# A change to a kernel

A Trainium2 kernel in raw Bass. Each change is traced through the code before it is run; then its result is given, and at the end why.

## The inputs

From the reference program:

~~~python
D_MODEL = 2048
BATCH = 1
SEQ = 256
DEPTH = 2
N_EVEN = (DEPTH + 1) // 2
N_ODD = DEPTH // 2
Q_BLOCK = 128
EPS = 1e-6
NEG_INF = -1e30
NSA_HEADS = 8
NSA_KV_HEADS = 2
NSA_GROUP = NSA_HEADS // NSA_KV_HEADS
NSA_HEAD_DIM = 128
CMP_LEN = 32
CMP_STRIDE = 16
CMP_HIDDEN = 256
SLC_LEN = 64
SLC_TOPN = 16
WINDOW = 512
MLA_HEADS = 8
MLA_Q_RANK = 512
MLA_KV_RANK = 512
MLA_NOPE = 128
MLA_ROPE = 64
MLA_V = 128
ROPE_THETA = 10000.0
FOX_HEADS = 16
FOX_HEAD_DIM = D_MODEL // FOX_HEADS
REL_BUCKETS = 32
REL_MAX_DIST = 4096
FFN_HIDDEN = ((8 * D_MODEL + 2) // 3 + 255) // 256 * 256
EVEN_SPLITS = (NSA_HEADS * NSA_HEAD_DIM, 3 * 2 * NSA_KV_HEADS * NSA_HEAD_DIM, 3 * NSA_HEADS,
               MLA_Q_RANK, MLA_KV_RANK, MLA_ROPE)
EVEN_IN = sum(EVEN_SPLITS)
EVEN_MIX = NSA_HEADS * NSA_HEAD_DIM + MLA_HEADS * MLA_V
FOX_SPLITS = (D_MODEL, D_MODEL, D_MODEL, FOX_HEADS, D_MODEL)
FOX_IN = sum(FOX_SPLITS)
kernel_name = 'hybrid_nsa_mla_fox_trunk'
~~~

The reference program's inputs, by name, type and shape:

~~~text
x: float32 [1, 256, 2048]
c: float32 [1, 2048]
positions: int32 [1, 256]
rel_bias: float32 [32, 8]
ada_w: float32 [2, 2048, 12288]
ada_b: float32 [2, 12288]
norm_mix: float32 [2, 2048]
norm_ffn: float32 [2, 2048]
ffn_w1: float32 [2, 2048, 5632]
ffn_w3: float32 [2, 2048, 5632]
ffn_w2: float32 [2, 5632, 2048]
even_w_in: float32 [1, 2048, 3672]
even_w_out: float32 [1, 2048, 2048]
nsa_gate_b: float32 [1, 24]
nsa_cmp_pos_k: float32 [1, 32, 128]
nsa_cmp_w1_k: float32 [1, 4096, 256]
nsa_cmp_w2_k: float32 [1, 256, 128]
nsa_cmp_pos_v: float32 [1, 32, 128]
nsa_cmp_w1_v: float32 [1, 4096, 256]
nsa_cmp_w2_v: float32 [1, 256, 128]
mla_q_norm: float32 [1, 512]
mla_w_uq: float32 [1, 512, 1536]
mla_kv_norm: float32 [1, 512]
mla_w_ukv: float32 [1, 512, 2048]
fox_w_in: float32 [1, 2048, 8208]
fox_w_out: float32 [1, 2048, 2048]
fox_f_b: float32 [1, 16]
fox_q_norm: float32 [1, 128]
fox_k_norm: float32 [1, 128]
final_norm: float32 [2048]
~~~

## The kernel

This version passes the check below. Parts that the changes do not touch are left out, as marked.

~~~python
from contextlib import ExitStack
import numpy as np
import concourse.bass as bass
import concourse.mybir as mybir
F32, F32R, BF16, I32 = mybir.dt.float32, mybir.dt.float32r, mybir.dt.bfloat16, mybir.dt.int32
ALU, ACT, AX = mybir.AluOpType, mybir.ActivationFunctionType, mybir.AxisListType
P, T, D, FF = 128, 256, 2048, 5632
KT = D // P
EPS, NEG = 1e-6, -1e30
RING = 4
SH1, SC1, G1, SH2, SC2, G2 = range(6)
N_CMP, CMP_LEN, CMP_STRIDE = 15, 32, 16
NSA_SCALE, MLA_SCALE, FOX_SCALE = 128 ** -0.5, 192 ** -0.5, 128 ** -0.5
# ... lines 14 to 23 left out
C_ID, C_UT, C_ONE, C_NEG, C_THR, C_INV, C_CM, C_CN = 0, 128, 256, 384, 512, 513, 545, 575
C_ALL = 605
V_C, V_MIX, V_FFN, V_QN, V_KVN, V_FQ, V_FK, V_PK = 0, 16, 48, 80, 84, 88, 89, 90
V_PV, V_ADA = 122, 154
# ... lines 28 to 37 left out
    for tb in range(2):
# ... lines 39 to 43 left out
    def __init__(self, kind, s, n, w_before, a_before, src=None, nk=0, cols=0, kt0=0):
        self.kind, self.s, self.n, self.w_before, self.a_before = kind, s, n, w_before, a_before
        self.src, self.nk, self.cols, self.kt0 = src, nk, cols, kt0
# ... lines 47 to 50 left out
        self.name, self.i, self.units, self.buf, self.before = name, i, units, buf, before
        self.w = [u for u in units if u.kind == "w"]
        self.key = (name, i)
class Signal:
    def __init__(self, sem, known):
        self.sem, self.known, self.noted, self.value = sem, known, {}, 0
    def tick(self, ins, key, by=1):
        ins.then_inc(self.sem, by)
        self.value += by
        self.noted[key] = self.value
# ... lines 61 to 65 left out
class Plan:
    def __init__(self):
        self.s = self.w = self.a = self.r = 0
        self.last = [None, None]
# ... lines 70 to 78 left out
    def chunk(self, name, i, weights, ada=0, buf=None):
        units, done = [], 0
        for j, (src, nk, cols, kt0) in enumerate(weights):
# ... lines 82 to 85 left out
        buf = i % 2 if buf is None else buf
        c = Chunk(name, i, units, buf, self.last[buf])
        self.last[buf] = c.key
# ... lines 89 to 93 left out
        self.layer, self.first, self.n, self.ada = layer, first, n, ada
        self.key = ("up", layer, part)
        self.na = 4 if ada else 0
        self.s0, self.w0, self.a0, self.before = plan.s, plan.w, plan.a, list(plan.last)
# ... lines 98 to 109 left out
        plan.last = [self.key + ("gate",), self.key + ("up",)]
    def at(self, kind, j):
        return self.pattern.index((kind, j))
class Machine:
    def __init__(self, nc, t, ctx, known):
# ... lines 115 to 129 left out
        self.WHI = sb("WHI", [P, 2, 2048], F32R)
        self.WLO = sb("WLO", [P, 2, 2048], F32R)
# ... lines 132 to 143 left out
        (self.BIAS, self.NV), (self.MV,), (self.QT_F,), (self.ACC2,) = overlay(
            [("BIAS", [P, 8, 384], F32), ("NV", [P, 2, 2, 256], F32)],
            [("MV", [P, 2, 8, P], F32)],
            [("QT_F", [P, 16, T], F32)],
            [("ACC2", [P, D], F32)])
# ... lines 149 to 151 left out
        self.TF = sb("TF", [P, 4, T])
        self.L = sb("L", [P, 2, 2, 384])
        self.PT = sb("PT", [P, 2, 2, 384])
        self.CON = sb("CON", [P, C_ALL])
        self.IDB = sb("IDB", [P, P], BF16)
        self.NEGB = sb("NEGB", [P, P], BF16)
# ... lines 158 to 162 left out
        self.GATES = sb("GATES", [P, 2, 24])
        self.GB = sb("GB", [P, 24])
        self.FB = sb("FB", [P, 16])
        self.ANG = sb("ANG", [P, 4, 32])
        (self.KRR, self.KRO, self.COS, self.SIN), (self.Z, self.CUM) = overlay(
            [("KRR", [P, 2, 64], F32), ("KRO", [P, 2, 64], F32), ("COS", [P, 2, 32], F32), ("SIN", [P, 2, 32], F32)],
            [("Z", [P, 4, 2, 16], F32), ("CUM", [P, 2, 16], F32)])
        self.PI = sb("PI", [P, 2], I32)
        self.PF = sb("PF", [P, 2])
        self.SS = sb("SS", [P, 8])
        self.RS = sb("RS", [P, 4, 8])
        self.MX, self.NM, self.SM, self.RC = (sb(n, [P, 2, 4]) for n in ("MX", "NM", "SM", "RC"))
        self.MC = sb("MC", [P, 16])
# ... lines 176 to 182 stand in the diff
        self.VROWS = [self.TF[:, 2 * (i // 2):2 * (i // 2) + 1, P * (i % 2):P * (i % 2) + P].rearrange("p a b -> p (a b)") for i in range(4)]
        self.OH = [s[:].rearrange("p a b -> p (a b)").bitcast(BF16)[:, 0:2048].rearrange("p (i t) -> p i t", t=P)
                   for s in (self.ST, self.S2)]
        self.PS = ctx.enter_context(nc.psum_tensor("PS", [P, 8, 512], F32))
        self.ID, self.UT, self.ONE = (self.CON[:, c:c + P] for c in (C_ID, C_UT, C_ONE))
# ... lines 188 to 194 left out
    def acc(self, buf):
        return self.PS[:, 2 * buf:2 * buf + 2, :]
    def tps(self, k):
        return self.PS[:, 4 + 2 * k:6 + 2 * k, :].rearrange("p a (b t) -> p (a b) t", t=T)
    def adder(self, vec):
        return self.ACC2 if vec == ADA_APART else self.ACC
    def make_plan(self, t):
        plan = self.plan = Plan()
        def rows(w, cols, n, per=4, tiles=KT):
# ... lines 204 to 207 left out
        self.even_in = [plan.chunk("even_in", i, rows(win, 512 * i + (24 if i > 4 else 0), 512), 2) for i in range(7)]
# ... lines 209 to 232 left out
        self.fox_at = {kp: s for s, kp in enumerate(self.fox_kind)}
# ... lines 234 to 237 left out
        during = {("fox", 4): 0, ("fox", 5): 1, ("fox", 7): 2, ("fox", 8): 3, ("fox", 10): 4, ("fox", 11): 5, ("fox_g", 0): 6, ("fox_g", 1): 7}
# ... lines 239 to 241 left out
        self.pairs = [(n, h) for n in ("sel", "win", "mla") for h in (0, 2, 4, 6)] + [("fox", h) for h in range(0, 16, 2)]
        self.finish_at = {("down00", 0): (0, G2), ("down01", 0): (1, SC1), ("down02", 0): (1, SH1), ("fox_g", 1): (1, G1), ("down10", 0): (1, G2)}
        self.finish_norm = {1: (0, SC2), 2: (1, SH2), 3: (1, SC2)}
        order = [("norm", 0, g) for g in range(4)] + [("even_in", i) for i in range(7)] + [("cmp", 0), ("cmp", 1)]
        order += [("mla", i) for i in range(6)] + [("rope", i) for i in range(3)] + [("mla", 6), ("mla", 7)] + [("even_o", g) for g in range(4)]
        for layer in range(2):
            order += [("norm", 2 * layer + 1, g) for g in range(4)]
            for k in range(3):
                order += [("up", layer, k), ("up", layer, k, "last")]
            if layer == 0:
                order += [("norm", 2, g) for g in range(4)] + [("fox", s) for s, (kind, _) in enumerate(self.fox_kind) if kind in "qk"]
                order += [("fox_g", i) for i in range(4)]
        self.before_batch = dict(zip(order[1:], order[:-1]))
# ... lines 255 to 261 stand in the diff
            return ("heads_kept", key)
        if name == "fox":
            return ({"q": "st_ready", "k": "st_ready", "v": "heads_kept", "f": "fz_ready"}[self.fox_kind[i][0]], key)
        if name == "fox_g":
            return ("og_ready", key)
        if name == "cmp":
            return ("st_copied", key)
# ... lines 269 to 271 left out
    def staged_by(self, key):
        return "st_copied" if key[0] in ("norm", "cmp", "mla") or key in [("even_in", i) for i in range(5)] else "st_ready"
    def t_freed_by(self, key):
        if key[0] in ("norm",) or key in (("even_in", 5), ("even_in", 6)):
            return ("tf_ready", key)
        if key[0] in ("even_o", "up", "fox_g"):
# ... lines 278 to 283 left out
def sync_program(block, nc, t, out, m):
    @block.sync
    def _(sp):
        kinds = m.plan.kinds
        def load(u):
            if u.s >= RING:
                if kinds[u.s - RING] == "r":
                    sp.wait_ge(m["row_used"].sem, (u.s - RING) // 2 + 1)
                elif kinds[u.s - RING] == "w":
                    sp.wait_ge(m["lo_ready"].sem, u.w_before - sum(k == "w" for k in kinds[u.s - RING + 1:u.s]))
                else:
                    sp.wait_ge(m["ada_used"].sem, u.a_before - sum(k == "a" for k in kinds[u.s - RING + 1:u.s]))
            slot, full = u.s % RING, m.raw_full[u.s % RING]
            if u.kind != "w":
                (layer, seg), kt = (u.vec, u.kt) if u.kind == "a" else (ADA_ROW, u.n)
                sp.dma_start(m.RAW[:, slot, :], t["ada_w"][layer][P * kt:P * kt + P, D * seg:D * seg + D]).then_inc(full, 16)
                return
            dst = m.w_view(m.RAW, u).rearrange("p (k n) -> p k n", n=u.cols)
            if isinstance(u.src, tuple):
                sp.dma_start(dst[:, :, 0:24], u.src[0]).then_inc(full, 16)
                m[f"kr_full{slot}"].tick(sp.dma_start(dst[:, :, 24:88], u.src[1]), u.kt0, 16)
            else:
                sp.dma_start(dst, u.src).then_inc(full, 16)
# ... lines 307 to 310 left out
        def load_up(up):
            w1, w3 = t["ffn_w1"][up.layer], t["ffn_w3"][up.layer]
            layer, seg = up.vec or (0, 0)
            with sp.Fori(0, up.n) as i:
                for j, (kind, n) in enumerate(up.pattern):
                    if j < RING:
                        sp.wait_ge(m["lo_ready"].sem, i * 8 + (up.w0 - (RING - 1 - j)))
                    else:
                        held, k = up.pattern[j - RING]
                        if held == "w":
                            sp.wait_ge(m["lo_ready"].sem, i * 8 + (up.w0 + k + 1))
                        else:
                            sp.wait_ge(m["ada_used"].sem, i * 4 + (up.a0 + k + 1))
                    slot = j % RING
                    if kind == "a":
                        src = t["ada_w"][layer][bass.ds(i * (4 * P) + P * n, P), D * seg:D * seg + D]
                        sp.dma_start(m.RAW[:, slot, :], src).then_inc(m.raw_full[slot], 16)
                    else:
                        src = (w1 if n < 4 else w3)[512 * (n % 4):512 * (n % 4) + 512, bass.ds(i * 512 + 512 * up.first, 512)]
                        sp.dma_start(m.RAW[:, slot, :].rearrange("p (k n) -> p k n", n=512),
                                     src.rearrange("(k p) n -> p k n", p=P)).then_inc(m.raw_full[slot], 16)
        m["con_full"].tick(sp.dma_start(m.CON[:], t["const_table"][:, :]), 0, 16)
        for at, src in ((V_C, t["c"].rearrange("a (k p) -> (a k) p", p=P)),
# ... lines 334 to 338 left out
            m["vec_full"].tick(sp.dma_start(m.VROWS[0][at:at + src.shape[0], :], src), "all", 16)
        m["vec_full"].tick(sp.dma_start(m.VROWS[1][0:32, :], t["nsa_cmp_pos_v"][0]), "all", 16)
        for i in range(2):
            m["vec_full"].tick(sp.dma_start(m.VROWS[2 + i][0:96, :], t["ada_b"][i].rearrange("(k p) -> k p", p=P)), "all", 16)
# ... lines 343 to 345 left out
        m["pos_full"].tick(sp.dma_start(m.POST_I, pos[0:1, :].to_broadcast([P, T])), "all", 16)
        m["pos_full"].tick(sp.dma_start(m.PI[:], pos[0].rearrange("(b p) -> p b", p=P), allow_slow_non_contiguous=True), "all", 16)
        for g in range(4):
            m["pos_full"].tick(sp.dma_start(m.RB[32 * g:32 * g + 32, :], t["rel_bias"][:, :]), "all", 16)
        sp.wait_ge(m["zeroed"].sem, m["zeroed"].at("shifted"))
        for g in range(4):
            m["pos_full"].tick(sp.dma_start(m.RBS[32 * g + 1:32 * g + 32, :], t["rel_bias"][0:31, :]), "all", 16)
# ... lines 353 to 359 stand in the diff
        load_chunks(m.cmp_in[:1])
        sp.wait_ge(m["w_used"].sem, m.even_in[-1].w[-1].n + 1)
        for i, n in enumerate(("nsa_cmp_w2_k", "nsa_cmp_w2_v")):
            m["w2c_full"].tick(sp.dma_start(m.W2C[:, i], t[n][0].rearrange("(k p) n -> p k n", p=P)), "all", 16)
        load_chunks(m.cmp_in[1:])
        for u in m.nsa_ada:
# ... lines 366 to 378 left out
        for tb in range(2):
            sp.wait_ge(m["result"].sem, m["result"].at(tb))
            m["stored"].tick(sp.dma_start(out[0, P * tb:P * tb + P, :], m.X[:, tb, :]), "all", 16)
        sp.wait_ge(m["stored"].sem, m["stored"].at("all"))
# ... lines 383 to 396 left out
def scalar_program(block, nc, t, out, m):
    @block.scalar
    def _(act):
        A = nc.scalar.activation
        def wait(name, key):
            act.wait_ge(m[name].sem, m[name].at(key))
        prepared = set()
        def hi(u):
# ... lines 405 to 410 left out
            if u.n >= 2:
                act.wait_ge(m["w_used"].sem, u.n - 1)
            A(m.w_view(m.WHI, u), m.w_view(m.RAW, u), ACT.Copy).then_inc(m["hi_ready"].sem, 1)
# ... lines 414 to 417 left out
        def chunk_done(c):
            act.wait_ge(m["w_used"].sem, c.w[-1].n + 1)
        def split_hi(key, dst, src):
            m["hi_split"].tick(A(dst, src, ACT.Copy), key)
        def run(chunks, first=lambda c: None, second=lambda c: None, then=(), between=lambda c, j: None):
# ... lines 423 to 450 left out
        def squares_after(key):
            def after(c):
# ... lines 453 to 478 left out
        wait("x_full", "all")
# ... lines 480 to 482 left out
        def even_first(c):
            if c.i == 7:
                wait("gates_in", c.key)
# ... lines 486 to 509 left out
        def exps(p):
            b = p % 2
            wait("nm_ready", p)
            for j in range(4):
                h, tb = j // 2, j % 2
                cols = slice(0, 128) if tb == 0 else slice(128, 384)
# ... lines 516 to 531 left out
        def mla_first(c):
# ... lines 533 to 539 left out
            src = m.acc(c.buf)[:, :, 0:n].rearrange("p b (h n) -> p b h n", h=2)[:, :, :, 128:n // 2]
            dst, h = (m.RP, 2 * c.i) if uq else (m.MV, 2 * (c.i - 4))
# ... lines 542 to 551 left out
        def ffn(parts, key, then):
            for k, (up, down) in enumerate(parts):
                following = (parts[k + 1][0].unit0,) if k < 2 else then
                silu, hs = m["silu_done"], m["hi_split"]
                t0, h0, st0 = m["t_done"].at(up.key), m["hi_ready"].sem, m["st_ready"].at(up.key)
                per = len(up.pattern)
                def hi_at(i, j):
                    s = up.at("w", j) if j < 8 else per
                    act.wait_ge(m.raw_full[s % RING], i * (16 * per // RING) + 16 * ((up.s0 + s) // RING + 1))
                    act.wait_ge(m["w_used"].sem, i * 8 + (up.w0 + j - 1))
                    A(m.WHI[:, j % 2, :], m.RAW[:, s % RING, :], ACT.Copy).then_inc(m["hi_ready"].sem, 1)
# ... lines 563 to 566 left out
                with act.Fori(0, up.n) as i:
# ... lines 568 to 570 left out
                    A(m.GHI[:, bass.ds(i * 4, 4), :], m.tps(0), ACT.Copy).then_inc(hs.sem, 1)
                    hi_at(i, 4)
                    hi_at(i, 5)
                    act.wait_ge(m["w_used"].sem, i * 8 + (up.w0 + 4))
                    act.wait_ge(m["st_ready"].sem, i + (st0 + 1))
                    A(m.S2[:], m.acc(0), ACT.Silu).then_inc(silu.sem, 1)
# ... lines 577 to 580 left out
                after = squares_after(key) if up.n == 3 else lambda c: None
                for c in down:
                    prep(c, (0, 1, 2))
                    if c.i == 0:
                        wait("t_done", up.key + ("last",))
                        split_hi(up.key + ("last",), m.GHI[:, 0:4, :], m.tps(0))
                    prep(c, (3,))
                    if c.i:
                        after(down[c.i - 1])
                for u in following:
                    hi(u)
                after(down[3])
        ffn(m.ffns[0], ("norm", 2), m.fox_in[0].w[:2])
        norm(2)
        def fox_first(c):
            chunk_done(c)
            if c.key[0] == "out1":
                return
            if c.key[0] == "fox_g":
                if c.i:
                    wait("st_ready", ("fox_g", c.i - 1))
                m["og_ready"].tick(A(m.S2[:], m.acc(c.buf), ACT.Sigmoid), c.key)
                return
# ... lines 604 to 612 stand in the diff
                if m.before_batch[c.key][0] == "fox":
                    wait("sq_summed", m.before_batch[c.key])
                m["sq_ready"].tick(A(m.S2[:], m.acc(c.buf), ACT.Square), c.key)
                root(c.key, 8)
        x_after = squares_after(("norm", 3))
# ... lines 618 to 624 left out
        def fox_between(c, j):
            if j == 2 and c.key in m.pair_in:
                exps(m.pair_in[c.key])
            if j == 0 and c is not fox_chunks[0]:
# ... lines 629 to 635 left out
def tensor_program(block, nc, t, out, m):
    @block.tensor
    def _(pe):
        mm, turn = nc.tensor.matmul, nc.tensor.transpose
        def wait(name, key):
            pe.wait_ge(m[name].sem, m[name].at(key))
        def product(u_n, nk, cols, stat, dst, first, last, rows=2):
            whi, wlo = (w[:, u_n % 2, 0:nk * cols].rearrange("p (k n) -> p k n", n=cols) for w in (m.WHI, m.WLO))
            for k in range(nk):
                for tb in range(rows):
                    xh, xl = stat(k, tb)
                    mm(dst(tb), xh, whi[:, k, :], start=first and k == 0, stop=False)
                    mm(dst(tb), xh, wlo[:, k, :], start=False, stop=False)
# ... lines 649 to 655 stand in the diff
                wait(*m.freed_by(c.before))
# ... lines 657 to 662 stand in the diff
        def finish(v):
            pe.wait_ge(m["ada_used"].sem, ADA_DONE[v])
            acc = m.adder(v)
            if v[1] in (G1, G2):
                if v == (1, G1):
                    wait("t_read", ("fox", m.fox_at["k", 3]))
                for q in range(4):
                    if q >= 2:
                        wait("row_read", (v, q - 2))
                    m["ada_sum"].tick(mm(m.PS[:, 6 + q % 2, :], m.ONE, acc[:, 512 * q:512 * q + 512], start=True, stop=True), (v, q))
            else:
                bank = m.sum_bank(v)
                for j in range(KT):
                    ins = mm(m.PS[:, bank, j:j + 1], acc[:, P * j:P * j + P], m.ONE[:, 0:1], start=True, stop=True)
                m["ada_sum"].tick(ins, (v, 3))
        def batch(key, blocks, k=0, st=True):
# ... lines 679 to 690 left out
        def staged(key, starts, k=0, tile=None):
# ... lines 692 to 694 left out
        def run(chunks, stat, ready, after=lambda c: None, rows=2, between=lambda c, j: None):
# ... lines 696 to 712 left out
        wait("vec_full", "all")
        for (at, n), rows in zip(((0, V_PV), (V_PV, 32), (V_ADA, 96), (V_ADA + 96, 96)), m.VROWS):
            ins = turn(m.PS[:, 4, at:at + n], rows[0:n, :], m.CON[0:n, C_ID:C_ID + n])
        m["vec_turned"].tick(ins, 0)
        def bias_piece(q):
            wait("oh_ready", q)
            if q >= 2:
                wait("bias_kept", q - 2)
# ... lines 721 to 726 left out
        for k, u in enumerate(m.prologue[1::2]):
            pe.wait_ge(m.raw_full[u.s % RING], 16 * (u.s // RING + 1))
            for q in range(4):
                ins = mm(m.PS[0:1, q, :], m.COND[:, k:k + 1], m.RAW[:, u.s % RING, 512 * q:512 * q + 512], start=k == 0, stop=k == KT - 1)
# ... lines 731 to 734 left out
        for j in range(KT):
            ins = mm(m.PS[:, 4, j:j + 1], m.XT[0:1, j // 2, P * (j % 2):P * (j % 2) + P], m.ONE[0:1, 0:1], start=True, stop=True)
        m["row_turned"].tick(ins, 0)
        finish((0, SH1))
        wait("modulated", 0)
        norm(0)
        def even_after(c):
            if c.i < 7:
# ... lines 743 to 748 stand in the diff
            batch(c.key, [(m.tps(0)[:, j, 0:30], m.ST[0:30, 0, P * j:P * j + P], 30) for j in range(2)])
            wait("t_read", c.key)
            wait("w2c_full", "all")
            if i == 0:
                for k in range(2):
                    ins = mm(m.PS[:, 6, 0:30], m.W2C[:, 0, k, :], m.HCT[:, k, :], start=k == 0, stop=k == 1)
            else:
                wait("kct_ready", 0)
                for g in range(2):
                    for k in range(2):
                        ins = mm(m.PS[0:15, 6, P * g:P * g + P], m.HCT[:, k, 15 * g:15 * g + 15], m.W2C[:, 1, k, :], start=k == 0, stop=k == 1)
            m["cmp_out"].tick(ins, i)
        wait("vcn_ready", 0)
        for tb in range(2):
# ... lines 763 to 767 left out
        for tb in range(2):
# ... lines 769 to 773 left out
        for tb, pt in enumerate((flat(m.TF[:]), flat(m.ST[:]))):
            for h in range(8):
                blk = 2 * h + tb
                ins = mm(m.PS[:, 4 + blk // 4, P * (blk % 4):P * (blk % 4) + P], pt[0:15, P * h:P * h + P], m.VCN[0:15, h // 4, :], start=True, stop=True)
        m["cmp_pv"].tick(ins, 0)
        wait("cmp_o", 0)
        def scores(p):
# ... lines 781 to 783 left out
            for j in range(2):
                h = h0 + j
                bank = m.PS[:, 2 * (p % 2) + j, :]
                for tb in range(2):
                    qs, n, at = slice(P * tb, P * tb + P), P + P * tb, P * tb
                    if name == "mla":
                        q, k = m.QN[:, h, qs], m.KN[:, h, 0:n]
# ... lines 791 to 800 stand in the diff
            if p > 0:
                wait("pt_ready", p - 1)
            for j in range(2):
                for s in range(3):
                    ins = turn(m.PS[:, 4 + j, P * s:P * s + P], m.L[:, p % 2, j, P * s:P * s + P], m.ID)
            m["p_turned"].tick(ins, p)
# ... lines 807 to 855 left out
        def ffn(parts, n_norm):
            for k, (up, down) in enumerate(parts):
# ... lines 858 to 864 left out
                wait("lo_split", ("norm", n_norm, 3))
                td.loop(up.key, up.n)
                with pe.Fori(0, up.n) as i:
                    for j in range(8):
                        buf = j // 4
# ... lines 870 to 874 left out
                        product(j, 4, 512, halves(m.AHI, m.ALO, 4 * (j % 4)), lambda tb: m.acc(buf)[:, tb, :],
                                j % 4 == 0, j % 4 == 3).then_inc(m["w_used"].sem, 1)
                        if j == 1:
                            pe.wait_ge(st.sem, i + (st0 + 1))
                            pe.wait_ge(m["lo_split"].sem, i + lo0)
# ... lines 880 to 883 left out
                for c in down:
                    if c.key in m.finish_at:
                        finish(m.finish_at[c.key])
                    for j, u in enumerate(c.w):
                        if j < up.n - 1:
                            pe.wait_ge(m["lo_split"].sem, lo0 + j + 2)
                        else:
                            wait("lo_split", up.key + ("last",))
# ... lines 892 to 896 left out
        def fox_scores(p):
# ... lines 898 to 900 left out
            for j in range(2):
                h = m.pairs[p][1] + j
                bank = m.PS[:, 4 + j, :]
                for tb in range(2):
                    qs, n, at = slice(P * tb, P * tb + P), P + P * tb, P * tb
                    mm(bank[:, at:at + n], m.QT_F[:, h, qs], m.KT_F[:, h, 0:n], start=True, stop=False)
                    mm(bank[:, at:at + n], m.CON[0:16, C_ID + h:C_ID + h + 1].to_broadcast([16, P]), m.CUMT[:, 0:n], start=False, stop=False)
                    ins = mm(bank[:, at + n - P:at + n], m.IDB[:], m.NEGB[:], start=False, stop=True)
            m["qk_done"].tick(ins, p)
        def fox_values(p):
            wait("pt_ready", p)
            wait("heads_kept", ("fox", m.fox_at["v", (p - 12) // 2]))
            for j in range(2):
                h = m.pairs[p][1] + j
                v = [m.V_F[:, h // 4, s, P * (h % 4):P * (h % 4) + P] for s in range(2)]
                pt = m.PT[:, p % 2, j, :]
                mm(m.PS[:, 4, 256 * j:256 * j + P], pt[:, 0:P], v[0], start=True, stop=True)
                o = m.PS[:, 4, 256 * j + P:256 * j + 256]
# ... lines 919 to 926 stand in the diff
        def cumulate_turned():
            wait("cum_ready", 0)
            for tb in range(2):
                ins = turn(m.PS[0:16, 5, P * tb:P * tb + P], m.CUM[:, tb, :], m.ID)
            m["cumt_done"].tick(ins, 0)
        def fox_after(c):
            if c.key[0] == "fox_g" or c.key[0] == "fox" and m.fox_kind[c.i][0] in "qk":
                if c.key == ("fox_g", 0):
# ... lines 935 to 940 stand in the diff
                cumulate_turned()
            if c.key in m.pair_in:
                p = m.pair_in[c.key]
                if j == 0:
                    fox_scores(p)
# ... lines 946 to 951 left out
        def fox_ready(c, j):
            return ("lo_split", ("fox_g", j)) if c.key[0] == "out1" else ("lo_split", ("norm", 2, j)) if c.i == 0 and c.key[0] == "fox" else None
# ... lines 954 to 956 left out
def vector_program(block, nc, t, out, m):
    @block.vector
    def _(dve):
        V = nc.vector
        TS, TT, STT = V.tensor_scalar, V.tensor_tensor, V.scalar_tensor_tensor
        def wait(name, key):
            dve.wait_ge(m[name].sem, m[name].at(key))
        def link(ins):
            s = m["dve_step"]
            s.tick(ins, "any")
            dve.wait_ge(s.sem, s.value)
        prepared = set()
        def lo(u):
# ... lines 970 to 973 left out
            if u.n >= 2:
                dve.wait_ge(m["w_used"].sem, u.n - 1)
            TT(m.w_view(m.WLO, u), m.w_view(m.RAW, u), m.w_view(m.WHI, u).bitcast(F32), ALU.subtract).then_inc(m["lo_ready"].sem, 1)
        def ada(u):
            v, kt, acc = u.vec, u.kt, m.adder(u.vec)
            dve.wait_ge(m.raw_full[u.s % RING], 16 * (u.s // RING + 1))
            raw = m.RAW[:, u.s % RING, :]
            if kt == 0:
                if v in ADA_BEFORE:
                    wait("ada_sum", (ADA_BEFORE[v], 3))
                TS(acc[:], raw, m.COND[:, 0:1], None, ALU.mult).then_inc(m["ada_used"].sem, 1)
            else:
                dve.wait_ge(m["ada_used"].sem, u.n)
                STT(out=acc[:], in0=raw, scalar=m.COND[:, kt:kt + 1], in1=acc[:], op0=ALU.mult, op1=ALU.add).then_inc(m["ada_used"].sem, 1)
        def finish(v):
            layer, seg = v
            n = 2 * layer + (seg >= SH2)
            if seg in (G1, G2):
# ... lines 992 to 996 left out
                dve.wait_ge(m["row_read"].sem, m["row_read"].value)
# ... lines 998 to 1000 left out
        def modulate(layer, seg, n, total):
            bias = m.VC[:, V_ADA + 96 * layer + KT * seg:V_ADA + 96 * layer + KT * seg + KT]
# ... lines 1003 to 1008 left out
        def chunk_done(c):
            dve.wait_ge(m["w_used"].sem, c.w[-1].n + 1)
        def run(chunks, first=lambda c: None, second=lambda c: None, then=(), between=lambda c, j: None):
# ... lines 1012 to 1032 left out
        def inverse_root(key, n, size):
            s = slice(0, n)
            wait("sq_summed" if key[0] == "fox" else "ss_ready", key)
# ... lines 1036 to 1049 left out
        def norm(n):
# ... lines 1051 to 1055 left out
            for g in range(4):
                wait("t_done", ("norm", n, g))
                if g:
                    wait("lo_split", ("norm", n, g - 1))
# ... lines 1060 to 1062 left out
                dve.wait_ge(m["tf_ready"].sem, m["tf_ready"].value)
# ... lines 1064 to 1069 left out
        wait("pos_full", "all")
# ... lines 1071 to 1077 left out
        for tb in range(2):
# ... lines 1079 to 1085 left out
        link(STT(out=m.ANG[:, 2:4, :], in0=m.ANG[:, 0:2, :], scalar=-1.0, in1=m.ANG[:, 0:2, :], op0=ALU.mult, op1=ALU.min))
        m["ang_ready"].tick(TS(m.ANG[:, 2:4, :], m.ANG[:, 2:4, :], np.pi / 2, None, ALU.add), 0)
        for a, (src, rest) in enumerate(((m.DL, m.DL2), (m.DL2, m.DL3), (m.DL3, None))):
# ... lines 1089 to 1096 left out
        def steps(q):
# ... lines 1098 to 1100 left out
            for i in range(16):
                ins = TS(m.OH[q % 2][:, i, :], m.POST[:, P * tb:P * tb + P], m.PSG[:, i0 + i:i0 + i + 1], m.CON[:, C_THR:C_THR + 1],
                         ALU.subtract, ALU.is_ge)
            m["oh_ready"].tick(ins, q)
        def keep_bias(q):
            tb, s0 = (0, 64 * q) if q < 2 else (1, 64 * (q - 2))
            wait("bias_sum", q)
            dst = m.BIAS[:, :, P * tb + s0:P * tb + s0 + 64].rearrange("p h s -> p s h")
            m["bias_kept"].tick(V.tensor_copy(dst, m.PS[:, 6 + q % 2, :].rearrange("p (s h) -> p s h", h=8)), q)
        wait("silu_done", "cond")
        for k, u in enumerate(m.prologue[0::2]):
            ada(u)
            if k % 2 and k <= 11:
                steps(k // 2)
# ... lines 1115 to 1120 stand in the diff
        wait("row_turned", 0)
        layer, seg = ADA_ROW
        modulate(layer, seg, 0, m.PS[:, 4, 0:KT])
        m["modulated"].tick(V.tensor_copy(m.MD[:, 0:1], m.GS[:, 0, 0:1]), 0)
        norm(0)
# ... lines 1126 to 1133 stand in the diff
                for tb in range(2):
                    m["st_ready"].tick(TS(m.ST[:, tb, :], m.acc(c.buf)[:, tb, :], m.RS[:, 3, tb:tb + 1], None, ALU.mult), c.key)
        def even_second(c):
            if c.i == 7:
                return
            wait("t_done", c.key)
            if c.i < 3:
                m["t_read"].tick(V.tensor_copy(m.XT[:, 4 * c.i:4 * c.i + 4, :], m.tps(0)), c.key)
            elif c.i < 5:
                at = 12 + 2 * (c.i - 3)
                m["t_read"].tick(V.tensor_copy(m.XT[:, at:at + 2, :], m.tps(0)[:, 0:2, :]), c.key)
            else:
                at, gain = 4 * (c.i - 5), (V_QN, V_KVN)[c.i - 5]
                for j in range(4):
                    m["tf_ready"].tick(TS(m.TF[:, j, :], m.tps(0)[:, j, :], m.VC[:, gain + j:gain + j + 1], None, ALU.mult), c.key)
                dve.wait_ge(m["tf_ready"].sem, m["tf_ready"].value)
# ... lines 1150 to 1155 stand in the diff
            at = (V_PK, V_PV)[i]
            for g in range(2):
                for half in range(2):
                    l0 = 16 * half
                    src = m.XT[:, 8 + 2 * i + g, l0:l0 + 240].rearrange("p (n l) -> p l n", l=16)
                    pos = m.VC[:, at + l0:at + l0 + 16].unsqueeze(2).to_broadcast([P, 16, 15])
                    ins = TT(m.BF[:, l0:l0 + 16, 15 * g:15 * g + 15], src, pos, ALU.add)
                    m["cmp_b"].tick(ins, i)
            wait("cmp_bhi", i)
            m["cmp_blo"].tick(TT(m.BLO[:], m.BF[:], m.BHI[:].bitcast(F32), ALU.subtract), i)
            for u in c.w:
                lo(u)
            wait("t_done", c.key)
            m["t_read"].tick(V.tensor_copy(m.HCT[:], m.tps(0)[:, 0:2, 0:30]), c.key)
# ... lines 1170 to 1182 left out
        link(STT(out=lc, in0=m.PS[:, 0, 0:240], scalar=NSA_SCALE, in1=bc, op0=ALU.mult, op1=ALU.add))
# ... lines 1184 to 1193 left out
        link(TS(m.SC[:, 0], m.SC[:, 0], 1e-30, None, ALU.max))
        link(V.reciprocal(m.SC[:, 1], m.SC[:, 0]))
        wait("gates_ready", 0)
        link(TT(m.SC[:, 2], m.SC[:, 1], m.GATES[:].rearrange("p b (h c) -> p (b h) c", c=3)[:, :, 0], ALU.mult))
        m["cmp_p"].tick(TT(lc3, lc3, spread(m.SC[:, 2]), ALU.mult), 0)
        wait("cmp_turned", 0)
        for tb, pt in enumerate((m.TF, m.ST)):
            m["cmp_pt"].tick(V.tensor_copy(flat(pt[:])[0:15, :], m.PS[0:15, 2 * tb:2 * tb + 2, :].rearrange("p a b -> p (a b)")), 0)
        wait("cmp_pv", 0)
        m["cmp_o"].tick(V.tensor_copy(flat(m.O[:, 0:8, :]), m.PS[:, 4:8, :].rearrange("p a b -> p (a b)")), 0)
        dve.wait_ge(m["cmp_o"].sem, m["cmp_o"].value)
        def logits(p):
            name, h0 = m.pairs[p]
            b = p % 2
            wait("qk_done", p)
            if p >= 2:
# ... lines 1210 to 1216 stand in the diff
                        cols = slice(P, 3 * P) if tb else slice(0, P)
                        ins = TS(dst[:, j, cols], m.PS[:, 4 + j, cols], FOX_SCALE, m.CUM[:, tb, h0 + j:h0 + j + 1], ALU.mult, ALU.add)
            else:
                ins = STT(out=dst, in0=src, scalar=NSA_SCALE, in1=m.BIAS[:, h0:h0 + 2, :], op0=ALU.mult, op1=ALU.add)
            m["l_ready"].tick(ins, p)
            dve.wait_ge(m["l_ready"].sem, m["l_ready"].value)
            V.tensor_reduce(m.MX[:, b, 0:4:2], m.L[:, b, :, 0:128], AX.X, ALU.max)
            link(V.tensor_reduce(m.MX[:, b, 1:4:2], m.L[:, b, :, 128:384], AX.X, ALU.max))
            m["nm_ready"].tick(TS(m.NM[:, b, :], m.MX[:, b, :], -1.0, None, ALU.mult), p)
        def outputs(p):
# ... lines 1227 to 1229 left out
            link(V.reciprocal(m.RC[:, b, :], m.SM[:, b, :]))
            ps = m.PS[:, 4 if name == "fox" else 6, :]
# ... lines 1232 to 1239 left out
            else:
                wait("pv_done", p)
                dst = m.QT_F[:, h0:h0 + 2, :] if name == "fox" else m.O[:, 8 + h0:10 + h0, :]
# ... lines 1243 to 1258 left out
        def mla_second(c):
            wait("t_done", c.key)
            dst, h = (m.QN, 2 * c.i) if c.i < 4 else (m.KN, 2 * (c.i - 4))
# ... lines 1262 to 1296 left out
        def residual(c):
            chunk_done(c)
            cols = slice(512 * c.i, 512 * c.i + 512)
            y = m.TF[:].rearrange("p (b j) t -> p b (j t)", b=2)
            m["y_read"].tick(TT(y, m.acc(c.buf), m.GROW[:, cols].unsqueeze(1).to_broadcast([P, 2, 512]), ALU.mult), c.key)
            dve.wait_ge(m["y_read"].sem, m["y_read"].value)
# ... lines 1303 to 1305 left out
        def ffn(parts, then):
            for k, (up, down) in enumerate(parts):
# ... lines 1308 to 1319 left out
                with dve.Fori(0, up.n) as i:
                    for s, (kind, j) in list(enumerate(up.pattern))[1:] + [(per, ("w", 8))]:
                        slot, full = s % RING, 16 * ((up.s0 + s) // RING + 1)
                        if kind == "a":
                            dve.wait_ge(m.raw_full[slot], i * (16 * per // RING) + full)
                            dve.wait_ge(m["ada_used"].sem, i * 4 + (up.a0 + j))
                            STT(out=m.ACC[:], in0=m.RAW[:, slot, :], scalar=m.COND[:, bass.ds(i * 4 + j, 1)], in1=m.ACC[:],
                                op0=ALU.mult, op1=ALU.add).then_inc(m["ada_used"].sem, 1)
                            continue
                        dve.wait_ge(m["hi_ready"].sem, i * 8 + (up.w0 + j + 1))
                        dve.wait_ge(m["w_used"].sem, i * 8 + (up.w0 + j - 1))
                        TT(m.WLO[:, j % 2, :], m.RAW[:, slot, :], m.WHI[:, j % 2, :].bitcast(F32), ALU.subtract).then_inc(m["lo_ready"].sem, 1)
                        if j == 1:
                            dve.wait_ge(m["w_used"].sem, i * 8 + up.w0)
                            dve.wait_ge(m["silu_done"].sem, i + s0)
                            dve.wait_ge(m["t_done"].sem, i + t0)
                            TT(m.ST[:], m.S2[:], m.acc(1), ALU.mult).then_inc(m["st_ready"].sem, 1)
                        if j == 3:
                            dve.wait_ge(m["hi_split"].sem, i + (h0 + 1))
                            at = bass.ds(i * 4, 4)
                            TT(m.GLO[:, at, :], m.tps(0), m.GHI[:, at, :].bitcast(F32), ALU.subtract).then_inc(m["lo_split"].sem, 1)
                def last_hidden(c):
                    dve.wait_ge(m["w_used"].sem, up.w0 + 8 * up.n)
# ... lines 1343 to 1346 left out
                    split_lo(up.key + ("last",), m.GLO[:, 0:4, :], m.tps(0), m.GHI[:, 0:4, :])
# ... lines 1348 to 1366 left out
        def fox_first(c):
# ... lines 1368 to 1370 left out
            if c.key[0] == "fox_g":
# ... lines 1372 to 1375 left out
                m["st_ready"].tick(TT(m.ST[:].rearrange("p b (h d) -> p b h d", h=4), m.S2[:].rearrange("p b (h d) -> p b h d", h=4), o, ALU.mult), c.key)
                return
            kind, part = m.fox_kind[c.i]
            if kind in "qk":
                wait("sq_ready", c.key)
                m["sq_summed"].tick(V.tensor_reduce(m.SS[:], flat(m.S2[:]).rearrange("p (a d) -> p a d", a=8), AX.X, ALU.add), c.key)
                inverse_root(c.key, 8, P)
                wait("t_done", m.before_batch[c.key])
                src = m.acc(c.buf).rearrange("p b (h d) -> p (b h) d", h=4)
# ... lines 1385 to 1394 stand in the diff
            elif c.key[0] == "fox" and m.fox_kind[c.i][0] in "qk":
                kind, part = m.fox_kind[c.i]
                wait("t_done", c.key)
                dst, gain = (m.QT_F, V_FQ) if kind == "q" else (m.KT_F, V_FK)
# ... lines 1399 to 1404 stand in the diff
            if c.key == ("fox", m.fox_at["v", 0]) and j == 0:
                wait("cumt_done", 0)
                m["cumt_ready"].tick(TS(m.CUMT, m.PS[0:16, 5, 0:256], -1.0 / FOX_SCALE, None, ALU.mult), 0)
            if j == 2 and c.key in m.pair_in:
                logits(m.pair_in[c.key])
            if j == 1 and c is not fox_chunks[0]:
# ... lines 1411 to 1418 left out
        for tb in range(2):
            link(TS(m.X[:, tb, :], m.X[:, tb, :], m.RS[:, 3, tb:tb + 1], None, ALU.mult))
# ... lines 1421 to 1446 left out
~~~

## The check

Each version is built for the chip and then run in the instruction-level simulator with its race detector on. The run must end, and the outputs must be finite and agree with the reference within bounds. A version can fail by a data race, a semaphore race, a deadlock, NaN or inf, wrong values, a read of memory that it has not written, or a refusal by the build. The simulator fills memory that was never written with NaN and refuses most reads of bytes that still belong to an earlier tile.

## Change 1, to the kernel above

~~~diff
--- before.py
+++ after.py
@@ -176,7 +176,8 @@
         self.SC = sb("SC", [P, 3, 16])
         G = self.GROW
         self.POST_I, self.POST = G[:, 0:256].bitcast(I32), G[:, 256:512]
-        self.CUMT = self.TF[0:16, 0, :]
+        self.CUMT, self.FZ, self.FE, self.FL = (self.TF[0:16, i, :] for i in range(4))
+        self.GK = self.TF[0:88, 0, :]
         self.PSG = G[:, 576:640]
         self.RB, self.RBS, self.DL, self.DL2, self.DL3 = (G[:, 640 + 8 * i:648 + 8 * i] for i in range(5))
         self.TBL = G[:, 704:752].bitcast(BF16).rearrange("p (a g h) -> p a g h", a=3, g=4)
@@ -255,7 +256,7 @@
     def freed_by(self, key):
         name, i = key[0], key[1]
         if name == "even_in":
-            return ("st_copied", key) if i < 3 else ("nv_ready", key) if i < 5 else ("st_ready", key) if i < 7 else ("gates_in", key)
+            return ("st_copied", key) if i < 3 else ("nv_ready", key) if i < 5 else ("st_ready", key) if i < 7 else ("gk_kept", key)
         if name == "up":
             return ("silu_done", key) if key[-1] == "gate" else ("st_ready", key[:3] + ("last",))
         if name == "mla":
@@ -353,7 +354,7 @@
         for tb in range(2):
             m["x_full"].tick(sp.dma_start(m.X[:, tb, :], t["x"][0, P * tb:P * tb + P, :]), "all", 16)
         m["x_full"].tick(sp.dma_start(m.GB[:], t["nsa_gate_b"][0:1, :].to_broadcast([P, 24])), "all", 16)
-        m["x_full"].tick(sp.dma_start(m.FB[:], t["fox_f_b"][0:1, :].to_broadcast([P, 16])), "all", 16)
+        m["x_full"].tick(sp.dma_start(m.FB[0:16, 0:1], t["fox_f_b"].rearrange("a h -> h a"), allow_slow_non_contiguous=True), "all", 16)
         for u in m.prologue[RING:]:
             load(u)
         load_chunks(m.even_in)
@@ -604,9 +605,9 @@
             kind, part = m.fox_kind[c.i]
             if kind == "f":
                 wait("fz_ready", c.key)
-                m["f_exp"].tick(A(m.Z[:, 1], m.Z[:, 1], ACT.Exp), 0)
+                m["f_exp"].tick(A(m.FE, m.FE, ACT.Exp), 0)
                 wait("f_exp", 0)
-                m["f_log"].tick(A(m.Z[:, 2], m.Z[:, 1], ACT.Ln, bias=1.0), 0)
+                m["f_log"].tick(A(m.FL, m.FE, ACT.Ln, bias=1.0), 0)
             elif kind == "v":
                 m["heads_kept"].tick(A(m.V_F[:, part], m.acc(c.buf), ACT.Copy), c.key)
             else:
@@ -649,7 +650,18 @@
                     ins = mm(dst(tb), xl, whi[:, k, :], start=False, stop=last and k == nk - 1)
             return ins
         def halves(hi, lo, at):
-            return lambda k, tb: (hi[:, at + k, P * tb:P * tb + P], lo[:, at + k, P * tb:P * tb + P])
+            def pick(k, tb):
+                cols = slice(0, T) if tb is None else slice(P * tb, P * tb + P)
+                return hi[:, at + k, cols], lo[:, at + k, cols]
+            return pick
+        def turned_product(u, stat, dst, first, last):
+            whi, wlo = (w[:, u.n % 2, 0:u.nk * u.cols].rearrange("p (k n) -> p k n", n=u.cols) for w in (m.WHI, m.WLO))
+            for k in range(u.nk):
+                xh, xl = stat(k, None)
+                mm(dst, whi[:, k, :], xh, start=first and k == 0, stop=False)
+                mm(dst, wlo[:, k, :], xh, start=False, stop=False)
+                ins = mm(dst, whi[:, k, :], xl, start=False, stop=last and k == u.nk - 1)
+            return ins
         def unit(c, j, stat, ready, rows=2):
             u = c.w[j]
             if j == 0 and c.before:
@@ -657,6 +669,9 @@
             if ready:
                 wait(*ready)
             pe.wait_ge(m["lo_ready"].sem, u.n + 1)
+            if c.key in (("even_in", 7), ("fox", m.fox_at["f", 0])):
+                turned_product(u, stat, m.acc(c.buf)[0:u.cols, 0, 0:T], j == 0, j == len(c.w) - 1).then_inc(m["w_used"].sem, 1)
+                return
             ins = product(u.n, u.nk, u.cols, stat, lambda tb: m.acc(c.buf)[0:P if rows == 2 else 30, tb, 0:u.cols],
                           j == 0, j == len(c.w) - 1, rows)
             ins.then_inc(m["w_used"].sem, 1)
@@ -743,6 +758,10 @@
                 staged(c.key, (0, P) if c.i in (3, 4) else range(0, 512, P))
         run(m.even_in, lambda c, u: halves(m.AHI, m.ALO, u.kt0), lambda c, j: ("lo_split", ("norm", 0, j)), even_after)
         finish((0, G1))
+        wait("gk_kept", ("even_in", 7))
+        for tb in range(2):
+            ins = turn(m.PS[:, 4, P * tb:P * tb + 88], m.GK[:, P * tb:P * tb + P], m.CON[0:88, C_ID:C_ID + 88])
+        m["gk_turned"].tick(ins, 0)
         for i, c in enumerate(m.cmp_in):
             for j, u in enumerate(c.w):
                 unit(c, j, lambda k, tb, u=u: (m.BHI[:, u.kt0 + k, :], m.BLO[:, u.kt0 + k, :]), ("cmp_blo", i), rows=1)
@@ -791,10 +810,9 @@
                         extra = (m.QR[0:64, h, qs], m.KRT[0:64, 0:n])
                     else:
                         q, k, extra = m.XT[:, h, qs], m.XT[:, (12 if name == "sel" else 14) + h // 4, 0:n], None
-                    mm(bank[:, at:at + n], q, k, start=True, stop=False)
+                    ins = mm(bank[:, at:at + n], q, k, start=True, stop=not extra)
                     if extra:
-                        mm(bank[:, at:at + n], *extra, start=False, stop=False)
-                    ins = mm(bank[:, at + n - P:at + n], m.IDB[:], m.NEGB[:], start=False, stop=True)
+                        ins = mm(bank[:, at:at + n], *extra, start=False, stop=True)
             m["qk_done"].tick(ins, p)
         def turn_p(p):
             wait("exp_done", p)
@@ -919,8 +937,13 @@
                 mm(o, pt[:, P:2 * P], v[0], start=True, stop=False)
                 ins = mm(o, pt[:, 2 * P:3 * P], v[1], start=False, stop=True)
             m["pv_done"].tick(ins, p)
+        def sigmoids_turned():
+            wait("ls_ready", 0)
+            for tb in range(2):
+                ins = turn(m.PS[:, 5, 16 * tb:16 * tb + 16], m.FZ[:, P * tb:P * tb + P], m.CON[0:16, C_ID:C_ID + 16])
+            m["ls_turned"].tick(ins, 0)
         def cumulate():
-            wait("ls_ready", 0)
+            wait("ls_kept", 0)
             mm(m.PS[:, 4, 0:16], m.UT, m.Z[:, 3, 0, :], start=True, stop=True)
             mm(m.PS[:, 4, 16:32], m.ONE, m.Z[:, 3, 0, :], start=True, stop=False)
             m["cum_done"].tick(mm(m.PS[:, 4, 16:32], m.UT, m.Z[:, 3, 1, :], start=False, stop=True), 0)
@@ -935,6 +958,8 @@
                     wait("row_read", ((1, G1), 3))
                 staged(c.key, range(0, 512, P), 1)
         def fox_between(c, j):
+            if c.key == ("fox", m.fox_at["k", 0]) and j == 1:
+                sigmoids_turned()
             if c.key == ("fox", m.fox_at["k", 0]) and j == 2:
                 cumulate()
             if c.key == ("fox", m.fox_at["k", 0]) and j == 3:
@@ -1115,6 +1140,11 @@
                 if k // 2:
                     keep_bias(k // 2 - 1)
         keep_bias(5)
+        dve.wait_ge(m["bias_kept"].sem, m["bias_kept"].value)
+        after = m.CON[:, C_NEG:C_NEG + P].unsqueeze(1).to_broadcast([P, 8, P])
+        for at in (0, T):
+            ins = TT(m.BIAS[:, :, at:at + P], m.BIAS[:, :, at:at + P], after, ALU.add)
+        link(ins)
         wait("row_used", KT - 1)
         m["row_kept"].tick(V.tensor_copy(m.XT[0:1, 0:8, :].rearrange("p a b -> p (a b)"), m.PS[0:1, 0:4, :].rearrange("p a b -> p (a b)")), 0)
         finish((0, SH1))
@@ -1126,8 +1156,7 @@
         def even_first(c):
             if c.i == 7:
                 chunk_done(c)
-                V.tensor_copy(m.KRR[:], m.acc(c.buf)[:, :, 24:88])
-                m["gates_in"].tick(TT(m.GATES[:], m.acc(c.buf)[:, :, 0:24], m.GB[:].unsqueeze(1).to_broadcast([P, 2, 24]), ALU.add), c.key)
+                m["gk_kept"].tick(V.tensor_copy(m.GK, m.acc(c.buf)[0:88, 0, 0:T]), c.key)
             elif c.i >= 5:
                 inverse_root(c.key, 2, 512)
                 wait("t_done", m.before_batch[c.key])
@@ -1150,6 +1179,10 @@
                 split_lo(c.key, m.CQL[:, at:at + 4, :], m.TF[:], m.CQH[:, at:at + 4, :])
         run(m.even_in, even_first, even_second, m.cmp_in[0].w[:2])
         finish((0, G1))
+        wait("gk_turned", 0)
+        gk = m.PS[:, 4, 0:T].rearrange("p (b n) -> p b n", b=2)
+        V.tensor_copy(m.KRR[:], gk[:, :, 24:88])
+        m["gates_in"].tick(TT(m.GATES[:], gk[:, :, 0:24], m.GB[:].unsqueeze(1).to_broadcast([P, 2, 24]), ALU.add), ("even_in", 7))
         for i, c in enumerate(m.cmp_in):
             if i:
                 chunk_done(m.cmp_in[0])
@@ -1210,7 +1243,10 @@
                 wait("p_turned", p - 2)
             src, dst = m.PS[:, 2 * b:2 * b + 2, 0:384], m.L[:, b]
             if name == "mla":
-                ins = TS(dst, src, MLA_SCALE, None, ALU.mult)
+                TS(dst[:, :, P:T], src[:, :, P:T], MLA_SCALE, None, ALU.mult)
+                after = m.CON[:, C_NEG:C_NEG + P].unsqueeze(1).to_broadcast([P, 2, P])
+                for at in (0, T):
+                    ins = STT(out=dst[:, :, at:at + P], in0=src[:, :, at:at + P], scalar=MLA_SCALE, in1=after, op0=ALU.mult, op1=ALU.add)
             elif name == "fox":
                 for j in range(2):
                     for tb in range(2):
@@ -1385,10 +1421,10 @@
                 m["st_ready"].tick(TT(flat(m.ST[:]).rearrange("p (a d) -> p a d", a=8), src, m.RS[:, 3, :].unsqueeze(2).to_broadcast([P, 8, P]), ALU.mult), c.key)
             elif kind == "f":
                 chunk_done(c)
-                link(TT(m.Z[:, 0], m.acc(c.buf)[:, :, 0:16], m.FB[:].unsqueeze(1).to_broadcast([P, 2, 16]), ALU.add))
-                m["fz_ready"].tick(STT(out=m.Z[:, 1], in0=m.Z[:, 0], scalar=-1.0, in1=m.Z[:, 0], op0=ALU.mult, op1=ALU.min), c.key)
+                link(TS(m.FZ, m.acc(c.buf)[0:16, 0, 0:T], m.FB[0:16, 0:1], None, ALU.add))
+                m["fz_ready"].tick(STT(out=m.FE, in0=m.FZ, scalar=-1.0, in1=m.FZ, op0=ALU.mult, op1=ALU.min), c.key)
                 wait("f_log", 0)
-                m["ls_ready"].tick(STT(out=m.Z[:, 3], in0=m.Z[:, 0], scalar=0.0, in1=m.Z[:, 2], op0=ALU.min, op1=ALU.subtract), 0)
+                m["ls_ready"].tick(STT(out=m.FZ, in0=m.FZ, scalar=0.0, in1=m.FL, op0=ALU.min, op1=ALU.subtract), 0)
         def fox_second(c):
             if c.key[0] == "fox_g":
                 split_lo(c.key, m.GLO[:, 4 * c.i:4 * c.i + 4, :], m.tps(1), m.GHI[:, 4 * c.i:4 * c.i + 4, :])
@@ -1399,6 +1435,9 @@
                 m["t_read"].tick(TS(dst[:, 4 * part:4 * part + 4, :], m.tps(1), m.VC[:, gain:gain + 1], None, ALU.mult), c.key)
         fox_chunks = m.fox_in + m.fox_g + m.fox_out
         def fox_between(c, j):
+            if c.key == ("fox", m.fox_at["k", 0]) and j == 2:
+                wait("ls_turned", 0)
+                m["ls_kept"].tick(V.tensor_copy(m.Z[:, 3], m.PS[:, 5, 0:32].rearrange("p (b h) -> p b h", b=2)), 0)
             if c.key == ("fox", m.fox_at["k", 0]) and j == 3:
                 wait("cum_done", 0)
                 m["cum_ready"].tick(V.tensor_copy(m.CUM[:], m.PS[:, 4, 0:32].rearrange("p (b h) -> p b h", b=2)), 0)
~~~

### Trace

1. The hunks in diff order.
- `CUMT, FZ, FE, FL` become `TF[0:16, i, :]` for i = 0..3, and `GK = TF[0:88, 0, :]`.
- `freed_by(("even_in", 7))` names `gk_kept` in place of `gates_in`.
- The FB DMA now fills `FB[0:16, 0:1]`, still +16 on `x_full`.
- ACT Exp and Ln move from Z to FE and FL.
- PE gets `halves` with `tb=None`, and `turned_product` for even_in 7 and fox f, writing `acc(buf)[0:cols, 0, 0:256]`.
- PE transposes GK into bank 4 and increments `gk_turned`.
- PE drops the NEGB matmul in the sel/win/mla scores.
- PE adds `sigmoids_turned` (bank 5) at k0 j 1, and `cumulate` waits for `ls_kept`.
- DVE adds C_NEG to BIAS, copies GK, reads gates from bank 4, masks mla logits, computes fox f on 16 partitions, and copies Z[:,3] at k0 j 2.

2. `turned_product` shapes. The stationary `whi[:, k, :]` is [128, 88] or [128, 16], and the moving `hi[:, at+k, 0:256]` is [128, 256]. The output is [88, 256] or [16, 256] fp32: 1 KiB per partition, inside one bank. The three products hi·hi, lo·hi and hi·lo match the terms of `product`. start is true only at unit 0, k 0. The Trainium skill (PSUM page) says that this clears the bank on the touched quadrants: partitions 0-95 for M = 88 and 0-31 for M = 16, which cover the output. The last unit's final matmul stops the group. `w_used` still receives one increment per unit, so `chunk_done` counts stay. `pick(k, None)` covers both token blocks, and ordinary callers still pass tb.

3. Can GK be clobbered, or clobber data in TF? even_second for i = 6 writes all of `m.TF[:, j, :]`, then splits it with `split_lo`. GK is written in even_first for i = 7.
- With second(6) before first(7), `split_lo` follows ACT's high split, DVE reads TF last, and GK lands on dead bytes.
- With the opposite order, GK would be overwritten.
- The bodies of the `run` helpers (lines 423-450 and 1012-1032) are left out, so the order is not printed.
- The printed `ffn` pipeline handles the previous result within the current chunk: DVE does the ST multiply of acc(1) at j == 1 and the GLO split at j == 3. No printed line puts second(6) after first(7).

4. Does ACT block the new handshake? Its `even_first` still has `if c.i == 7: wait("gates_in", c.key)`. The increment now comes after DVE's `run(..., m.cmp_in[0].w[:2])`, `finish((0, G1))` and `gk_turned`.
- DVE's lo of cmp w[0] and w[1] needs their `hi_ready` from ACT. If ACT issued those after first(7), the cycle ACT → gates_in → DVE lo → hi_ready → ACT would close.
- In the printed ffn, ACT issues `hi_at(i, 4)` and `hi_at(i, 5)` before evacuating acc(0) with Silu. Likewise `for u in following: hi(u)` precedes `after(down[3])`. The scheme is two units ahead, then evacuation.
- hi of cmp w[1] needs `w_used` >= u.n - 1, which PE supplies by running chunk 7 without gates_in.
- Under that scheme ACT has both highs done before waiting. The run body itself is unseen, so this stays a residual risk.

5. PE and DVE around the handshake. PE finishes the run and does `finish((0, G1))`, which needs `ada_used` and `row_read` (v,0), (v,1). It then waits for `gk_kept`, ticked by DVE inside its run. DVE's finish follows its run, then it waits for `gk_turned`. No printed edge runs backward: PE's finish is served by DVE's finish, and the turn comes next.

6. Bank 4 at the turn. Its previous reader is DVE's second(6) from `tps(0)`. If step 3's order holds, `gk_kept` follows those reads on the in-order DVE queue, and second(6) also waits for `tf_ready`. The next writer is `batch(("cmp", 0))`. It follows cmp units waiting on `cmp_blo` 0, which DVE produces after the gates_in add. The reads of `gk` are therefore ordered before it.

7. Turn geometry. `GK[:, 128*tb : +128]` is [88, 128]; the output is [128, 88] at column 0 or 128; the identity is 88 by 88. DVE views `PS[:, 4, 0:256]` as b = 2, n = 128 and reads 0:24 and 24:88, the two column DMAs' layout. The KRR copy precedes the `gates_in` instruction on the same FIFO engine. Each operation has one PSUM input.

8. acc(1) reuse. Chunk 7 has buf 1, and the next even user is cmp 1, waiting on `gk_kept`. That instruction is the only reader of the turned result in acc, so the replaced key is right.

9. BIAS mask. tb 0 occupies columns 0:128; tb 1 occupies 128:384 with its diagonal block at 256:384. `for at in (0, T)` hits 0 and 256. The wait on `bias_kept.value` orders the in-place reads, and `link(ins)` covers the final TT, after the first in FIFO order. Masked logits change from about -8.8e28 to -1e30, and both give exp 0. Every row keeps its diagonal key. The construction of `bc` is left out; the printed lines show no harm to it.

10. Scores. For sel and win, extra is None, so `stop=not extra` is True. For mla, the second matmul stops the group. The tb 1 start clears bits after tb 0 is complete. mla logits cover 128:256 by TS, then 0:128 and 256:384 by STT: all 384 columns. C_NEG is SBUF and src is PSUM. `l_ready` rides on the last one and is waited for before the max.

11. Fox f values. `fox_f_b` rearranged gives [16, 1], matching `FB[0:16, 0:1]`, the only FB bytes now read. FZ = acc + bias is linked; FE = min(-z, z). ACT makes exp, waits, and takes log(1 + e) into FL. DVE waits for `f_log` and writes min(z, 0) - FL into FZ. That is elementwise in place, with FE's read complete because `fz_ready` preceded it.

12. TF during fox. norm(2)'s splits precede the f chunk's first. q/k second writes QT_F or KT_F directly. CUMT uses row 0 at v0; FZ is row 1. Residual's TF writes come with output chunks, after the scores. No printed line writes row 1 between `ls_ready` and the turn.

13. The k0 chain. PE j 1 waits for `ls_ready` (DVE first(f)) and turns into bank 5. DVE j 2 waits for `ls_turned` and copies to Z[:, 3]. PE j 2 waits for `ls_kept` and cumulates into bank 4. DVE j 3 waits for `cum_done`. The new DVE wait trails PE by one unit, exactly the spacing of the j 2 / j 3 pair. Does unit 2 form a cycle? PE's j 1 turn needs nothing of lo(2), so it does not. Bank 5 is next written by `cumulate_turned`, which waits for `cum_ready`, later on DVE than the copy. The copy view (b = 2, h = 16) fits columns 0:32.

14. Weighing. No fault follows from the printed lines. The riskiest new access is GK in TF block 0 together with ACT's remaining `wait("gates_in", c.key)`. Its closing evidence is the lookahead order seen in `for u in following: hi(u)` before `after(down[3])`. The forecast is a pass; a deadlock at ACT's chunk-7 wait is the main alternative.

Verdict before the run: it passes the check (chance of passing: 77 in 100).

### Result

The version failed with a data race.

~~~text
RaceCondition: Single-core race (core 0)
WRITE(TF) without proper synchronization with prior op READ(TF) which is DVE instruction #271, but this WRITE is only synchronized with DVE instructions through #270.
Prior Instruction I-12691 : DVE TensorTensor wait:S[hi_split]>=6 out=[dt.float32r@CQL_set+1024:[[2048, 128], [1, 1024]]] in=[dt.float32@TF_set:[[1024, 128], [1, 1024]], dt.float32@CQH_set+1024:[[2048, 128], [1, 1024]]] op=AluOpType.subtract  update:S[lo_split]++1
Current Instruction I-12702 : DVE TensorCopy wait:S[w_used]>=32 out=[dt.float32@TF_set:[[1024, 88], [1, 256]]] in=[dt.float32@PS_set+1024:[[4096, 88], [1, 256]]]  update:S[gk_kept]++1
~~~

## Trying a fix

The READ(TF) is DVE #271, the `split_lo` subtract of ("even_in", 6), which increments `lo_split`. The WRITE(TF) is the new copy into `GK`, `TF[0:88, 0, :]`, emitted in `even_first` for chunk 7. DVE has waited for `tf_ready`, which reaches only #270. The copy's `w_used` >= 32 adds nothing about the split, because PE runs chunk 7 from the norm splits and needs no CQL. Queue order starts the copy after the subtract but does not prove its reads finished. Moving GK from separate buffers into TF set this off. The repair must make DVE observe its own split before the copy; ACT's TF reads are already covered by `hi_split`. The f chunk's TF writes look safe, since PE consumed the norm 2 splits before the `w_used` that `chunk_done` awaits.

~~~diff
--- before.py
+++ after.py
@@ -1157,4 +1157,5 @@
             if c.i == 7:
                 chunk_done(c)
+                wait("lo_split", ("even_in", 6))
                 m["gk_kept"].tick(V.tensor_copy(m.GK, m.acc(c.buf)[0:88, 0, 0:T]), c.key)
             elif c.i >= 5:
~~~

The wait counts the named subtract, which stands earlier on the DVE queue, so the copy follows its completion and no cycle arises from this wait. The key is likely noted by `split_lo`, as the norm waits are. What remains is whatever the race hid: ACT's chunk-7 wait for `gates_in`, now incremented after DVE's run, could still deadlock if ACT prepares the cmp units later, and the fox gate chain has not yet been reached. Chance of passing: 77 in 100.

The patched version passed the check.

The check confirms that the wait orders the copy into `GK` after the split's read, and that the rest of the change, ACT's `gates_in` handshake included, runs to the end; the patched version was not run on a chip. The patch cures the fault and gives up no part of the change. "Moving GK from separate buffers into TF" is false: `GK` is new, and the chunk wrote `KRR` and `GATES` directly before.

## Why change 1 failed

The deciding rule comes from the message: a later DVE write needs a wait or an explicit drain that covers the earlier DVE read, and queue order is not accepted. Before the change, `even_first` for i = 7 wrote `KRR` and `GATES`, never TF, so the pair did not exist.

Chip harm is unsettled. The Trainium skill's VectorE page measures stale reads for same-engine read-after-write and describes instructions that are not held as able to start before earlier ones finish. What it measures there is a read after a write; the pair here is a write after a read.

The trace in hindsight. Step 3 went wrong. For the order in which the split comes first it wrote "DVE reads TF last, and GK lands on dead bytes", taking issue order as completion of the read. It asked only which body `run` calls first, and the order it judged safe is the one that raced. The printed code was enough to ask further: in `even_first` for i = 7 only `chunk_done(c)` stood before the copy, and no printed wait between the split and the copy named `lo_split`. The same program writes `dve.wait_ge(m["tf_ready"].sem, m["tf_ready"].value)` and `link(...)` between its own dependent steps.

Step 6 leans in part on "the in-order DVE queue", but it also names the `tf_ready` wait, which does complete the reads of `tps(0)`. Steps 7 and 9 also speak of FIFO order, but there a wait stands on the increment of the later of two DVE instructions, and the check counts such a wait as covering the earlier one too, as "through #270" in the message shows. The copy into `GK` had no wait on the split or on anything after it.

Step 14 named the GK access as riskiest but offered the lookahead order as its closing evidence, which says nothing about a DVE read finishing. Its "No fault follows from the printed lines" carries step 3's error on: the printed lines show no wait that covers the split, and the body of DVE's `run` is left out. Its alternative, a deadlock at ACT's `gates_in` wait, did not occur; the patched version keeps that handshake.

To carry over. When a DVE instruction writes a buffer that an earlier DVE instruction reads, look for an explicit drain between them or a wait that covers the completion of that read: on its own increment, on that of a later DVE compute instruction, or on another engine's count that is ordered after one of these. Of another engine's work, a wait on PE's count covers only what PE's own waits had covered.
